# A change to a kernel

A Trainium2 kernel in raw Bass. Each change is traced through the code before it is run; then its result is given, and at the end why.

## The inputs

From the reference program:

~~~python
D_MODEL = 1024
BATCH = 1
SEQ = 1024
DEPTH = 1
MIX_WIDTH = D_MODEL
PLE_DIM = 256
DA_WIDTH = MIX_WIDTH // 2
DA_HEADS = 4
DA_V_DIM = DA_WIDTH // DA_HEADS
DA_HEAD_DIM = DA_V_DIM // 2
ROT_DIM = DA_HEAD_DIM // 4
ROPE_THETA = 500000.0
Q_BLOCK = 128
HG_WIDTH = MIX_WIDTH - DA_WIDTH
HG_HEADS = 4
HG_KEY_DIM = HG_WIDTH // HG_HEADS
HG_VAL_DIM = HG_WIDTH // HG_HEADS
CHUNK = 64
D_FF = 2816
CONV_WIDTH = 3
EPS = 1e-6
IN_SPLIT_SIZES = (
    DA_HEADS * 2 * DA_HEAD_DIM,
    DA_HEADS * 2 * DA_HEAD_DIM,
    DA_HEADS * DA_V_DIM,
    HG_HEADS * HG_KEY_DIM,
    HG_HEADS * HG_KEY_DIM,
    HG_HEADS * HG_KEY_DIM,
    HG_HEADS * HG_VAL_DIM,
    HG_HEADS * HG_VAL_DIM,
)
IN_COLS = sum(IN_SPLIT_SIZES)
IN_SPLIT_POINTS = tuple(int(c) for c in np.cumsum(IN_SPLIT_SIZES)[:-1])
HEAD_DIM = 64
CONV_HEADS = 4
ATTN_HEADS = 8
SGU_HEADS = 4
CONV_W = CONV_HEADS * HEAD_DIM
ATTN_W = ATTN_HEADS * HEAD_DIM
SGU_W = SGU_HEADS * HEAD_DIM
D_MIX = CONV_W + ATTN_W + SGU_W
def setup_inputs(seed=0):
    out = dict(first_inputs(seed))
    for name, value in second_inputs(seed + 1).items():
        if name != "x":
            out[name + "_2"] = value
    return out
def setup_inputs(seed=0):
    import zlib
    import numpy as np
    out = dict(_drawn_inputs(seed))
    spreads = {}
    factors = {'lam_q1': 64.0,
     'hg_lb_gamma': 3.104,
     'ffn_conv_b': 5.149,
     'norm_ple_g': 6.537,
     'q_norm_g_2': 5.144,
     'k_norm_g_2': 7.132,
     'sgu_norm_g_2': 6.376,
     'sgu_b_2': 4.696,
     'norm3_g_2': 36.358}
    for name, (base, spread) in spreads.items():
        noise = np.random.default_rng([zlib.crc32(name.encode()), seed]).standard_normal(out[name].shape)
        drawn = base * np.exp(spread * noise) if base else spread * noise
        out[name] = jnp.asarray(drawn.astype(out[name].dtype))
    for name, factor in factors.items():
        out[name] = (out[name] * factor).astype(out[name].dtype)
    return out
~~~

## The kernel

This version passes the check below. Parts that the changes do not touch are left out, as marked.

~~~python
from contextlib import ExitStack
import numpy as np
import concourse.bass as bass
from concourse import mybir
F32 = mybir.dt.float32
F32R = mybir.dt.float32r
I32 = mybir.dt.int32
ALU = mybir.AluOpType
ACT = mybir.ActivationFunctionType
AX_X = mybir.AxisListType.X
P = 128
T = 1024
HALF = 512
KT = 8
FT = 22
# ... lines 16 to 20 left out
HEADS = 4
LEVELS = 7
# ... lines 23 to 28 left out
for _name, _n in (("norm_mix", 8), ("norm_ffn", 8), ("norm_ple", 8), ("final", 8), ("norm1", 8),
                  ("norm2", 8), ("norm3", 8), ("conv_w0", FT), ("conv_w1", FT), ("conv_w2", FT),
# ... lines 31 to 60 left out
U_SU = U_CV1 + 3
U_OUT2 = U_SU + 2
U_F1 = []
U_F2 = []
_u = U_OUT2 + KT
# ... lines 66 to 84 left out
F_FF = F_MIX + KT
F_MIX2 = F_FF + FT
F_FF2 = F_MIX2 + KT
Q_MIX, Q_FFN, Q_PLE, Q_1, Q_2, Q_3 = range(0, 6 * KT, KT)
# ... lines 89 to 96 left out
def filling(u0, n, slots, nk=KT, first=0, end=None):
    steps = [(u, hf, k) for u in range(u0, u0 + n) for hf in range(2) for k in range(nk)][first:end]
# ... lines 99 to 113 left out
def bass_two_blocks(nc, io):
    ctx = ExitStack()
    with ctx:
        def at(name, cols, off, dt=F32, parts=P):
            shape = [parts, *cols] if isinstance(cols, tuple) else [parts, cols]
            return nc.alloc_sbuf_tensor_at(name, shape, dt, offset=SBUF_BASE + off)
        def sem(name):
            return ctx.enter_context(nc.semaphore(name))
        KB = 1024
        a_hi = at("a_hi", (KT, T), 0, F32R)
        a_lo = at("a_lo", (KT, T), 32 * KB, F32R)
        b_hi = at("b_hi", (KT, T), 64 * KB, F32R)
        b_lo = at("b_lo", (KT, T), 96 * KB, F32R)
        x = at("x", (KT, T), 128 * KB)
        mix = at("mix", (KT, T), 128 * KB)
# ... lines 129 to 132 left out
        TMP = 188 * KB
        pad_a = at("pad_a", (2, 1032), TMP)
        sq = at("sq", (2, 1032), TMP)
        c_buf = at("c_buf", T, TMP + 8256)
        ss = at("ss", T, TMP + 8256 + 4096)
        CST = TMP + 8256 + 8192
# ... lines 139 to 151 left out
        S0 = 64 * KB
# ... lines 153 to 156 left out
        dqs = [[at(f"dqs{m}_even", T, (152 + 4 * m) * KB, F32R) for m in range(2)],
               [at(f"dqs{m}_odd", T, TMP + 8256 + 4096 * m, F32R) for m in range(2)]]
        dkk = [[at(f"dkk{m}_even", T, S0 + (53 + 4 * m) * KB, F32R) for m in range(2)],
               [at(f"dkk{m}_odd", T, TMP + 4096 * m, F32R) for m in range(2)]]
# ... lines 161 to 175 left out
        hq = [at("hq_even", T, S0), at("hq_odd", T, TMP)]
        hz = [[at("hzf_even", T, S0 + 4 * KB), at("hzb_even", T, S0 + 8 * KB)],
              [at("hzf_odd", T, TMP + 4 * KB), at("hzb_odd", T, TMP + 8256 + 4096)]]
# ... lines 179 to 188 left out
        hmask = at("hmask", (LEVELS, P), TMP + 8256, I32)
        def decays(l):
            if l == 0:
                return hf_, 0
            return hdec, 2 * (T - (T >> (l - 1)))
        def strided(tile, first, *dims):
            whole = tile[:, :, :] if len(tile.shape) == 3 else tile[:, :]
            return bass.AP(tensor=whole.tensor, offset=first, ap=[whole.ap[0], *dims])
        def halves(tile, l, first, n):
            hs = 1 << l
            return strided(tile, first, [2 * hs, n // (2 * hs)], [T + hs, 2], [1, hs])
        sk = [at("sk_even", (2, T), S0), at("sk_odd", (2, T), 128 * KB)]
        sv = at("sv", T, S0 + 8 * KB)
        svt = at("svt", (KT, P), S0 + 12 * KB)
        sb = at("sb", (4, HALF), S0 + 16 * KB)
        sa = at("sa", (4, HALF), S0 + 24 * KB)
        srem = at("srem", (2, T + 8), S0 + 32 * KB)
        sw = at("sw", (4, HALF), S0 + 41 * KB)
        swt = at("swt", (4, HALF), S0 + 49 * KB)
        past = at("past", T, TMP)
        ctri = at("ctri", P, TMP + 4 * KB)
# ... lines 210 to 216 stand in the diff
        gmask = at("gmask", P, S0 + 35 * KB)
        p_raw = at("p_raw", (PT, T), S0 + 56 * KB)
        emb = [at(f"emb{k}", T, S0 + (4 * k if k < 6 else 8 + 4 * k) * KB) for k in range(KT)]
        fsq = at("fsq", (2, T), S0 + 40 * KB)
        fss = at("fss", (2, T), S0 + 48 * KB)
        ps = ctx.enter_context(nc.psum_tensor("ps", [P, 8, HALF], F32))
        def banks(a, n=2):
            return ps[:, a:a + n, :].rearrange("p a b -> p (a b)")
        x_back = nc.dram_tensor("x_back", (P, KT, T), F32, kind="Internal").ap()
        rope = nc.dram_tensor("rope", (3, 8, T), F32, kind="Internal").ap()
        param_in = sem("param_in")
        w_in = [sem(f"w_in{s}") for s in range(2)]
        w_hi_done = sem("w_hi_done")
        w_split = sem("w_split")
        acc_full = sem("acc_full")
        acc_free = sem("acc_free")
        x_in = [sem(f"x_in{k}") for k in range(KT)]
        x_out = sem("x_out")
# ... lines 235 to 276 left out
        mix_ready = sem("mix_ready")
# ... lines 278 to 309 left out
        gs_mm = sem("gs_mm")
        conv_done = sem("conv_done")
        act_done = sem("act_done")
        f_hi = sem("f_hi")
        f_lo = sem("f_lo")
# ... lines 315 to 326 left out
        g_done = sem("g_done")
# ... lines 328 to 333 left out
        def _(sp_):
# ... lines 335 to 384 left out
            def weights(name, u0, n, cols=(T, T), first=0):
# ... lines 386 to 391 left out
                with sp_.Fori(first, n // 2, 1) as i:
# ... lines 393 to 395 left out
            weights("w_mix", U_DA, U_OUT, first=(3 * HEADS + 4) // 2)
# ... lines 397 to 411 left out
            weights("w_mix2", U_SB, U_OUT2 - U_SB)
            weights("w_out2", U_OUT2, KT)
# ... lines 414 to 422 left out
        def _(pool):
# ... lines 424 to 430 left out
            def split(u0, n, cols=(T, T)):
                def one_unit(u, s, turn, first):
                    if not first:
                        pool.wait_ge(w_in[s], 16 * (turn + 1))
# ... lines 435 to 438 left out
                    nc.gpsimd.tensor_tensor(w_lo[:, s, 0:cols[s]], w_raw[:, s, 0:cols[s]],
                                            w_hi[:, s, 0:cols[s]].bitcast(F32), ALU.subtract).then_inc(w_split, 1)
# ... lines 441 to 461 left out
        def _(pe):
            mm = nc.tensor.matmul
            def k_step(u, hf, k, s, hi, lo, nk, bank=None, free=None):
                bank = hf if bank is None else bank
                if k == 0 and hf == 0:
                    pe.wait_ge(w_split, u + 1)
                if k == 0 and free is not None:
                    pe.wait_ge(acc_free, free)
                elif k == 0 and bank == hf and not (isinstance(u, int) and half_no(u, hf) <= 2):
                    pe.wait_ge(acc_free, half_no(u, hf) - 2)
                cols = slice(hf * HALF, hf * HALF + HALF)
                wh, wl = w_hi[:, s, k * P:(k + 1) * P], w_lo[:, s, k * P:(k + 1) * P]
                mm(ps[:, bank, :], wh, hi[:, k, cols], start=(k == 0), stop=False)
                mm(ps[:, bank, :], wh, lo[:, k, cols], start=False, stop=False)
                last = mm(ps[:, bank, :], wl, hi[:, k, cols], start=False, stop=(k == nk - 1))
                if k == nk - 1:
                    last.then_inc(acc_full, 1)
                return last
            def gemm_half(u, hf, s, hi, lo, nk, wait_k=None, first=0, end=None):
                for k in range(first, nk if end is None else end):
                    if wait_k:
                        wait_k(k)
                    k_step(u, hf, k, s, hi, lo, nk)
            def fill(slot):
                for u, hf, k in slot:
                    k_step(u, hf, k, u % 2, a_hi, a_lo, KT)
            def fill_out(slot):
                for u, hf, k in slot:
                    if u == U_OUT and hf == 0:
                        pe.wait_ge(f_lo, F_MIX + k + 1)
                    j = u - U_OUT
                    if k == 0 and j == 1:
                        pe.wait_ge(mix_ready, 2 * HEADS - 1)
                    free = half_no(u, hf) - (4 if 0 < j < 7 else 2)
                    k_step(u, hf, k, u % 2, a_hi, a_lo, HEADS, out_bank(j, hf), free)
            def gated_half(u, hf, k):
# ... lines 498 to 505 left out
                last = mm(ps[:, hf, :], wl, mg_hi[k][:, cols], start=False, stop=(k == HEADS - 1))
                if k == HEADS - 1:
                    last.then_inc(acc_full, 1)
            def gemm(u, s, hi, lo, nk, wait_k=None):
                gemm_half(u, 0, s, hi, lo, nk, wait_k)
                gemm_half(u, 1, s, hi, lo, nk)
            def gemm_loop(u0, n, hi, lo, nk, wait_k=None, first=0):
                with pe.Fori(first, n // 2, 1) as i:
                    for s in range(2):
                        gemm(u0 + 2 * i + s, s, hi, lo, nk, wait_k if s == 0 else None)
            def down_loop(u0, n, f):
                for hf in range(2):
                    for k in range(n - 1):
                        if hf == 0:
                            pe.wait_ge(f_lo, f - n + k + 1)
                        k_step(u0, hf, k, 0, b_hi, b_lo, n)
                pe.wait_ge(f_lo, f)
                for hf in range(2):
                    k_step(u0, hf, n - 1, 0, b_hi, b_lo, n)
                for hf in range(2):
                    for k in range(n):
                        k_step(u0 + 1, hf, k, 1, b_hi, b_lo, n, 2 + hf)
                gemm_loop(u0, KT, b_hi, b_lo, n, first=1)
            def st_sums(src, rhs, ncol, first=0, more=False):
                for c in range(KT):
                    last = mm(ps[:, 7, first + c * ncol:first + (c + 1) * ncol], src[:, c * P:(c + 1) * P],
                              rhs, start=True, stop=True)
                if not more:
                    last.then_inc(st_sum, 1)
            def st_bcast(n, ncol, bank, first=0, more=False):
                pe.wait_ge(st_inv, n + 1)
                rows_ = P // ncol
                for c in range(KT):
                    for j in range(ncol):
                        at_ = first + ncol * c + j
                        lhs = sm[:, 3, at_:at_ + 1].to_broadcast([P, rows_])
                        last = mm(ps[rows_ * j:rows_ * (j + 1), bank + c // 4, (c % 4) * P:(c % 4 + 1) * P],
                                  lhs, ident[:, :], start=True, stop=True)
                if not more:
                    last.then_inc(st_bc, 1)
            def transposes(src, bank, done):
                for c in range(KT):
                    last = nc.tensor.transpose(ps[:, bank + c // 4, (c % 4) * P:(c % 4 + 1) * P],
                                               src[:, c * P:(c + 1) * P], ident[:, :])
                last.then_inc(done, 1)
            def normed_unit(n, q0, u0, ss_count):
                gemm_half(u0, 0, 0, a_hi, a_lo, KT, lambda k: pe.wait_ge(h_lo, q0 + k + 1))
                pe.wait_ge(ss_ready, ss_count)
                st_sums(ss, one, 1)
                gemm_half(u0, 1, 0, a_hi, a_lo, KT)
# ... lines 556 to 561 left out
            for k in range(KT):
                pe.wait_ge(h_lo, k + 1)
                for u in range(2):
                    for hf in range(2):
                        k_step(u, hf, k, u, a_hi, a_lo, KT, 2 * u + hf)
            pe.wait_ge(ss_ready, KT)
            st_sums(ss, one, 1)
            for k in range(2):
                k_step(2, 0, k, 0, a_hi, a_lo, KT, 4)
            st_bcast(N_MIX, 1, 5)
            for k in range(2, KT):
                k_step(2, 0, k, 0, a_hi, a_lo, KT, 4)
            def scores(h, qt, m):
# ... lines 575 to 581 left out
                for hf in range(2):
                    last = mm(ps[:, 2 + 2 * m + hf, :], dqz[m][:, t], dkl[h % 2][:, hf * HALF:(hf + 1) * HALF],
                              start=False, stop=True)
                last.then_inc(scored, 1)
            def turn_weights(h, qt, r):
# ... lines 587 to 590 left out
                for c in range(4):
                    last = nc.tensor.transpose(ps[:, 6, c * P:(c + 1) * P],
                                               de0[:, g % 2, (4 * r + c) * P:(4 * r + c + 1) * P],
                                               ident[:, :])
                last.then_inc(w_tr, 1)
            def weigh(h, qt):
# ... lines 597 to 599 left out
                for c in range(KT):
                    if c % 4 == 0:
                        pe.wait_ge(wt_ready, 2 * g + c // 4 + 1)
                    last = mm(ps[:, 7, (qt % 4) * P:(qt % 4 + 1) * P], dvt[:, c, :],
                              dwt[:, c // 4, (c % 4) * P:(c % 4 + 1) * P], start=(c == 0),
                              stop=(c == KT - 1))
                last.then_inc(o_mm, 1)
# ... lines 607 to 610 left out
            gemm_half(U_DA + 2, 1, (U_DA + 2) % 2, a_hi, a_lo, KT)
# ... lines 612 to 614 left out
            for t in (1, 0):
                for hf in range(2):
                    last = mm(ps[:, 2 + 2 * t + hf, :], swapm[:, :], dq[0][:, t, hf * HALF:(hf + 1) * HALF],
                              start=True, stop=True)
                last.then_inc(swapped, 1)
            pe.wait_ge(qk_ready, 1)
            values_turned(0)
            for h in range(HEADS):
# ... lines 623 to 627 left out
                for qt in range(KT):
# ... lines 629 to 644 left out
                    if qt == 1 and h:
                        pe.wait_ge(mix_ready, h)
# ... lines 647 to 657 left out
            for h in range(HEADS):
# ... lines 659 to 661 left out
                gemm_half(u + 3, 0, (u + 3) % 2, a_hi, a_lo, KT)
                pe.wait_ge(o_sq, HEADS + h)
                st_sums(hkd_flat if h else ang, one, 1)
                gemm_half(u + 3, 1, (u + 3) % 2, a_hi, a_lo, KT)
                gemm_half(u + 4, 0, (u + 4) % 2, a_hi, a_lo, KT)
# ... lines 667 to 670 left out
                for c in range(KT):
                    last = mm(ps[:, 4 + c // 4, (c % 4) * P:(c % 4 + 1) * P], hatt[:, c * P:(c + 1) * P],
                              hq[h % 2][:, c * P:(c + 1) * P], start=True, stop=True)
                last.then_inc(lvl_mm, 1)
                gemm_half(u + 4, 1, (u + 4) % 2, a_hi, a_lo, KT)
                pe.wait_ge(q_first, h + 1)
                pe.wait_ge(v_ready, HEADS + h + 1)
                for l in range(LEVELS):
                    for g in range(2):
# ... lines 680 to 684 left out
                        for c in range(4 * g, 4 * g + 4):
                            last = mm(ps[:, (4, 2)[l % 2] + g, (c % 4) * P:(c % 4 + 1) * P],
                                      hkd[:, c, :], halves(hqd, l, c * P, P), start=True,
                                      stop=True)
                        last.then_inc(lvl_mm, 1)
                        add(slots[i])
                pe.wait_ge(decayed, 14 * h + 14)
                for d in range(2):
# ... lines 693 to 702 left out
                    for c in range(KT):
                        last = mm(ps[:, 4 + c // 4, (c % 4) * P:(c % 4 + 1) * P], hkd[:, c, :],
                                  hvt[:, c, :], start=True, stop=True)
                    last.then_inc(kv_mm, 1)
                    add(slots[2 * LEVELS + 2 * d + 1])
                pe.wait_ge(state_ready, 2 * h + 2)
                pe.wait_ge(mix_ready, HEADS + h)
                if h + 1 == HEADS:
                    pe.wait_ge(acc_free, half_no(U_OUT + 5, 1))
                for c in range(KT):
# ... lines 713 to 718 left out
                    for n, (lhs, rhs) in enumerate(parts):
                        last = mm(ps[:, 6 + c // 4, (c % 4) * P:(c % 4 + 1) * P], lhs, rhs,
                                  start=(n == 0), stop=(n == len(parts) - 1))
                last.then_inc(ho_mm, 1)
            tail = out_tail()
            fill_out(tail[0])
            pe.wait_ge(o_sq, 2 * HEADS)
            st_sums(hkd_flat, one, 1)
            fill_out(tail[1])
            st_bcast(N_HG + HEADS - 1, 1, 4)
            fill_out(tail[2])
            pe.wait_ge(f_lo, F_MIX + KT - 1)
            for hf in range(2):
                for k in range(HEADS - 1):
                    gated_half(U_OUTH, hf, k)
            pe.wait_ge(f_lo, F_MIX + KT)
            for hf in range(2):
                gated_half(U_OUTH, hf, HEADS - 1)
            for u in range(U_OUTH + 1, U_OUTH + KT):
# ... lines 738 to 748 stand in the diff
                    normed_unit(N_FFN, Q_FFN, U_GU[0], Q_FFN + KT)
                    gemm(U_GU[0] + 1, 1, a_hi, a_lo, KT)
                    gemm_loop(U_GU[0], 2 * n, a_hi, a_lo, KT, first=1)
                else:
                    gemm_loop(U_GU[gi], 2 * n, a_hi, a_lo, KT)
                f += n
                down_loop(U_DN[gi], n, f)
            def embedding(n, q0, u0, turn):
                per = KT // NE
                for v in range(NE):
                    u = u0 + v
                    pe.wait_ge(w_split, u + 1)
                    for t in range(per):
                        for hf in range(2):
                            e = 2 * (per * v + t) + hf
                            if e >= 3:
                                pe.wait_ge(e_out, 2 * KT * turn + e - 2)
                            elif turn:
                                pe.wait_ge(e_out, 2 * KT)
                            c = slice(hf * HALF, (hf + 1) * HALF)
                            for k in range(PT):
                                if e == 0:
                                    pe.wait_ge(p_lo, 2 * turn + k + 1)
                                w = slice((PT * t + k) * P, (PT * t + k + 1) * P)
                                out = ps[:, 2 + e % 3, :]
                                mm(out, w_hi[:, u % 2, w], b_hi[:, 6 + k, c], start=(k == 0), stop=False)
                                mm(out, w_hi[:, u % 2, w], b_lo[:, 6 + k, c], start=False, stop=False)
                                last = mm(out, w_lo[:, u % 2, w], b_hi[:, 6 + k, c], start=False,
                                          stop=(k == PT - 1))
                            if t < per - 1 or hf == 0:
                                last.then_inc(e_mm, 1)
                    last.then_inc(acc_full, 2)
# ... lines 781 to 785 left out
                gemm_loop(u0 + NE, KT, a_hi, a_lo, KT)
            embedding(N_PLE, Q_PLE, U_PLE, 0)
            gemm_half(U_SB, 0, 0, a_hi, a_lo, KT, lambda k: pe.wait_ge(h_lo, Q_1 + k + 1))
# ... lines 789 to 791 left out
            gemm_half(U_SB, 1, 0, a_hi, a_lo, KT)
            st_bcast(N_1, 1, 5)
            for c in range(KT):
                last = mm(ps[:, 2 + c // 4, (c % 4) * P:(c % 4 + 1) * P], sm[:, 0, c:c + 1].to_broadcast([P, P]),
                          ident[:, :], start=True, stop=True)
            last.then_inc(st_bc, 1)
# ... lines 798 to 806 left out
            def turn(p, n, hh):
# ... lines 808 to 811 left out
                for b in range(w // P):
                    last = nc.tensor.transpose(ps[:, 6, b * P:(b + 1) * P],
                                               sw[:, 2 * (s % 2) + hh, b * P:(b + 1) * P], ident[:, :])
                last.then_inc(sw_tr, 1)
            def values(p, n):
# ... lines 817 to 821 left out
                for b in range(w // P):
                    for hh in range(2):
                        r = slice(64 * hh, 64 * hh + 64)
                        last = mm(ps[r, 7, (j % 4) * P:(j % 4 + 1) * P], svt[:, k0 // P + b, r],
                                  swt[:, 2 * (s % 2) + hh, b * P:(b + 1) * P], start=(masked and b == 0),
                                  stop=((j < 4 or not masked) and b == w // P - 1), skip_group_check=True)
                last.then_inc(so_mm, 2)
            gemm(U_SB + 1, 1, a_hi, a_lo, KT)
            for p in range(HEADS):
                u = U_SB + 3 * p
                gemm_half(u + 2, 0, (u + 2) % 2, a_hi, a_lo, KT)
# ... lines 833 to 841 left out
                gemm_half(u + 2, 1, (u + 2) % 2, a_hi, a_lo, KT, end=3)
                st_bcast(N_QK + p, 2, 4, 0, True)
                st_bcast(N_QK + p, 2, 2, 16)
                gemm_half(u + 2, 1, (u + 2) % 2, a_hi, a_lo, KT, first=3)
# ... lines 846 to 851 left out
                for n in range(NSEG + 2):
# ... lines 853 to 858 left out
                    for hh in range(2):
                        if 1 <= n <= NSEG:
                            turn(p, n - 1, hh)
                        if n <= NSEG:
                            fill(slots[2 * n + hh])
            def proj(u, hf):
                gemm_half(u, hf, u % 2, a_hi, a_lo, KT)
# ... lines 866 to 868 left out
            def gate_mix(j):
                pe.wait_ge(gt_ready, 2)
                if j:
                    pe.wait_ge(g_done, 2)
                for hh in range(2):
                    for c in range(KT):
                        last = mm(ps[:, 4 + 2 * hh + c // 4, (c % 4) * P:(c % 4 + 1) * P], gvt[:, j, c, :],
                                  gw[:, 2 * j + hh, :], start=True, stop=True)
                last.then_inc(gs_mm, 1)
            for j in range(2):
                gemm(U_SV + j, (U_SV + j) % 2, a_hi, a_lo, KT)
            proj(U_CV1, 0)
            pe.wait_ge(so_out, 2 * HEADS)
            pe.wait_ge(g_sq, 2)
            st_sums(c_buf, blk2, 2, 0, True)
            st_sums(ss, blk2, 2, 16)
            proj(U_CV1, 1)
            proj(U_CV1 + 1, 0)
            st_bcast(N_SG, 2, 4, 0, True)
            st_bcast(N_SG, 2, 2, 16)
            proj(U_CV1 + 1, 1)
            gate_transposes(0, 6)
            proj(U_CV1 + 2, 0)
            gate_transposes(1, 2)
            proj(U_CV1 + 2, 1)
            pe.wait_ge(gw_ready, 1)
            gate_mix(0)
# ... lines 896 to 902 stand in the diff
                    normed_unit(N_2, Q_2, U_F1[0], Q_2 + KT)
                    gemm(U_F1[0] + 1, 1, a_hi, a_lo, KT)
                    gemm_loop(U_F1[0], n, a_hi, a_lo, KT, first=1)
                else:
                    gemm_loop(U_F1[gi], n, a_hi, a_lo, KT)
                f += n
                down_loop(U_F2[gi], n, f)
            embedding(N_3, Q_3, U_PLE2, 1)
        @block.vector
        def _(dve):
            tt = nc.vector.tensor_tensor
            ts = nc.vector.tensor_scalar
            stt = nc.vector.scalar_tensor_tensor
            steps = [0]
            def step(ins):
                ins.then_inc(dve_step, 1)
                steps[0] += 1
                dve.wait_ge(dve_step, steps[0])
# ... lines 921 to 924 left out
            def leave(u, dst, first=0, bank=0):
                for hf in range(2):
                    dve.wait_ge(acc_full, half_no(u, hf))
                    tt(dst[:, first + hf * HALF:first + (hf + 1) * HALF], ps[:, bank + hf, :],
                       rstd[:, hf * HALF:(hf + 1) * HALF], ALU.mult).then_inc(acc_free, 1)
            def leave_half(u, hf, dst, bank=None):
                dve.wait_ge(acc_full, half_no(u, hf))
                tt(dst[:, hf * HALF:(hf + 1) * HALF], ps[:, hf if bank is None else bank, :], rstd[:, hf * HALF:(hf + 1) * HALF],
                   ALU.mult).then_inc(acc_free, 1)
            def evict(slot, u0, dsts):
                for u, hf in finished(slot):
                    leave_half(u, hf, dsts[u - u0])
            def prep(q, k, gain, xk):
                dve.wait_ge(h_hi, q + k + 1)
                stt(a_lo[:, k, :], xk, gain, a_hi[:, k, :].bitcast(F32), ALU.mult,
                    ALU.subtract).then_inc(h_lo, 1)
# ... lines 941 to 966 left out
            step(tt(dcol("g0", 0, 8), col("gamma0", 0, 8), dcol("lb", 0, 8), ALU.subtract))
            tt(dcol("g1", 0, 8), col("gamma1", 0, 8), dcol("lb", 0, 8), ALU.subtract).then_inc(g_ready, 1)
            def table(n, off):
# ... lines 970 to 972 left out
                step(ts(w, w, MAGIC, None, ALU.subtract))
# ... lines 974 to 988 left out
            step(stt(dcol("neg_lam"), dcol("lame", 1), LAMBDA_INIT, dcol("lame", 0), ALU.subtract,
                     ALU.subtract))
# ... lines 991 to 996 left out
            for k in range(KT):
                dve.wait_ge(x_in[k], 16)
                dve.wait_ge(h_hi, k + 1)
                stt(a_lo[:, k, :], x[:, k, :], col("norm_mix", k), a_hi[:, k, :].bitcast(F32), ALU.mult,
                    ALU.subtract).then_inc(h_lo, 1)
# ... lines 1002 to 1006 left out
            leave(U_DA, dq[0][:, 1, :])
            leave(U_DA + 1, dq[0][:, 0, :], 0, 2)
            leave_half(U_DA + 2, 0, dv[:, :], 4)
            dve.wait_ge(cs_in, 128)
            leave_half(U_DA + 2, 1, dv[:, :])
# ... lines 1012 to 1044 left out
            def low(h, t, m):
# ... lines 1046 to 1048 left out
                ins = tt(dkl[h % 2][r, :] if t else dqs[h % 2][m][o, :], dq[h % 2][r, t, :], hi, ALU.subtract)
                if m:
                    ins.then_inc(qk_low, 1)
            def da_norm(h, bank):
                dve.wait_ge(st_bc, N_DA + h + 1)
                stt(mix[:, h, :], mix[:, h, :], dcol("subln"), banks(bank), ALU.mult,
                    ALU.mult).then_inc(mix_ready, 1)
# ... lines 1056 to 1101 left out
            def hg_norm(h, bank):
                dve.wait_ge(st_bc, N_HG + h + 1)
                step(stt(mix[:, HEADS + h, :], mix[:, HEADS + h, :], col("hgn"), banks(bank), ALU.mult,
                         ALU.mult))
                dve.wait_ge(silu_done, h + 1)
                tt(mix[:, HEADS + h, :], mix[:, HEADS + h, :], hg[:, :], ALU.mult).then_inc(mix_ready, 1)
            def mix_low(k, lo, hi):
                dve.wait_ge(f_hi, F_MIX + k + 1)
                tt(lo, mix[:, k, :], hi.bitcast(F32), ALU.subtract).then_inc(f_lo, 1)
# ... lines 1111 to 1116 left out
            for h in range(HEADS):
# ... lines 1118 to 1128 left out
                def decay_pairs(l):
                    src, first = decays(l)
                    dst, to = decays(l + 1)
                    n = T >> (l + 1)
                    step(tt(strided(dst, to, [n, 2], [1, n]), strided(src, first, [2 * n, 2], [2, n]),
                            strided(src, first + 1, [2 * n, 2], [2, n]), ALU.mult))
# ... lines 1135 to 1143 left out
                leave_half(u + 3, 0, hv[:, :])
# ... lines 1145 to 1150 left out
                leave_half(u + 3, 1, hv[:, :])
                if h == 0:
                    da_norm(HEADS - 1, 6)
                else:
                    hg_norm(h - 1, 6)
                    dve.wait_ge(mix_ready, HEADS + h)
                leave_half(u + 4, 0, hg[:, :])
# ... lines 1158 to 1161 left out
                leave_half(u + 4, 1, hg[:, :])
                dve.wait_ge(q_first, h + 1)
                def decay(l, g):
                    hs, n = 1 << l, HALF >> (l + 1)
                    src, first = decays(l)
                    nb = T >> l
                    at_ = first + g * (nb // 2)
# ... lines 1169 to 1197 left out
                for d in range(2):
                    n = 2 * h + d
                    dve.wait_ge(kv_mm, n + 1)
                    far, first = decays(LEVELS)
                    order = range(KT) if d == 0 else range(KT - 1, -1, -1)
                    order = list(order)
                    for a, c in zip(order[:-1], order[1:]):
                        kv = ps[:, 4 + a // 4, (a % 4) * P:(a % 4 + 1) * P]
                        dst = hk[:, d, c * P:(c + 1) * P]
                        if a == order[0]:
                            ins = nc.vector.tensor_copy(dst, kv)
                        else:
                            ins = stt(dst, hk[:, d, a * P:(a + 1) * P],
                                      far[:, first + KT * d + a:first + KT * d + a + 1], kv, ALU.mult, ALU.add)
                        if c == order[-1]:
                            ins.then_inc(state_ready, 1)
                        else:
                            step(ins)
                    if d == 0:
                        leaves(slots[2 * LEVELS + 1] + slots[2 * LEVELS + 2])
                leaves(slots[2 * LEVELS + 3])
            tail = out_tail()
            add_part(tail[0])
            st_inverse(N_HG + HEADS - 1, 8, 1.0 / P)
            add_part(tail[1])
# ... lines 1223 to 1242 stand in the diff
                    add_to_x(u0 + k, k)
                    dve.wait_ge(acc_free, half_no(u0 + k, 1))
                    prep(q, k, col(gain, k), x[:, k, :])
            def down(u0, last, q=0, gain=None, turn=0):
                if not last:
                    add_to_x(u0, 0)
                    add_to_x(u0 + 1, 1, bank=2)
                    with dve.Fori(2, KT, 1) as i:
                        for hf in range(2):
                            dve.wait_ge(acc_full, half_no(u0 + i, hf))
                            xk = x[:, bass.ds(i, 1), hf * HALF:(hf + 1) * HALF].rearrange("p a b -> p (a b)")
                            tt(xk, ps[:, hf, :], xk, ALU.add).then_inc(acc_free, 1)
                    return
                add_to_x(u0, 0)
                step(nc.vector.memset(ss[:, :], 0.0))
                for k in range(KT):
                    if k:
                        add_to_x(u0 + k, k, bank=2 if k == 1 else 0)
                    dve.wait_ge(acc_free, half_no(u0 + k, 1))
                    prep(q, k, col(gain, k), x[:, k, :])
                    if 1 <= k <= PT:
                        split_embedding(turn, k - 1)
# ... lines 1265 to 1276 left out
            def hidden_tile(u, s, f, fi):
                if not (isinstance(fi, int) and fi < 2):
                    dve.wait_ge(f_lo, f - 1)
                leave(u, pad_a[:, s, :], 1)
# ... lines 1281 to 1290 left out
                leave(u + 1, pad_a[:, s, :], 1)
# ... lines 1292 to 1294 left out
            def remainder(f, s, j, first):
                dve.wait_ge(f_hi, f + 1)
                lo = b_lo[:, bass.ds(j, 1), :].rearrange("p a b -> p (a b)")
                hi = b_hi[:, bass.ds(j, 1), :].rearrange("p a b -> p (a b)").bitcast(F32)
                tt(lo, pad_a[:, s, first:first + T], hi, ALU.subtract).then_inc(f_lo, 1)
            def split_embedding(turn, k):
                dve.wait_ge(p_hi, 2 * turn + k + 1)
                tt(b_lo[:, 6 + k, :], p_raw[:, k, :], b_hi[:, 6 + k, :].bitcast(F32),
                   ALU.subtract).then_inc(p_lo, 1)
# ... lines 1304 to 1317 left out
            def final_low(k):
                dve.wait_ge(h_hi, Q_1 + k + 1)
                stt(a_lo[:, k, :], x[:, k, :], dcol("fin_n1", k), a_hi[:, k, :].bitcast(F32), ALU.mult,
                    ALU.subtract).then_inc(h_lo, 1)
# ... lines 1322 to 1325 left out
            def embedding(u0, turn, rs):
                if turn == 0:
                    step(nc.vector.memset(fss[:, :, :], 0.0))
                dve.wait_ge(rstd_ready, rs)
                dve.wait_ge(ss_ready, Q_PLE + KT if turn == 0 else Q_3 + KT)
                dve.wait_ge(e_out, 2 * KT * (turn + 1))
                for k in range(KT):
                    leave(u0 + NE + k, pad_a[:, 0, :])
                    for hf in range(2):
                        c = slice(hf * HALF, (hf + 1) * HALF)
                        dve.wait_ge(pg_sig, 2 * (KT * turn + k) + hf + 1)
# ... lines 1337 to 1343 left out
                    dve.wait_ge(x_done, KT * turn + k + 1)
                    if turn == 0:
# ... lines 1346 to 1365 left out
            leave(U_SB, sk[0][:, 0, :])
# ... lines 1367 to 1370 left out
            def remains(p, n, hh):
# ... lines 1372 to 1377 left out
                first = 1.0 if masked else srem[:, hh, top:top + 1]
                also = past[:, T - w:T] if masked else past[:, 0:w]
                nc.vector.tensor_tensor_scan(srem[:, hh, top - w:top][:, ::-1],
                                             sb[:, 2 * (s % 2) + hh, 0:w][:, ::-1], also[:, ::-1], first,
# ... lines 1382 to 1397 left out
            leave(U_SB + 1, sk[0][:, 1, :])
            for p in range(HEADS):
                u = U_SB + 3 * p
                n = N_QK + p
                leave_half(u + 2, 0, sv[:, :])
                st_inverse(n, 32, 1.0 / 64)
                dve.wait_ge(st_bc, n + 1)
                for t, gain in enumerate((dcol("qn"), col("kn"))):
                    stt(sk[p % 2][:, t, :], sk[p % 2][:, t, :], gain, banks(4 - 2 * t), ALU.mult,
                        ALU.mult).then_inc(qk2_ready, 1)
                leave_half(u + 2, 1, sv[:, :])
# ... lines 1409 to 1422 left out
            def short_conv(j):
# ... lines 1424 to 1428 left out
                tt(mix[:, j, :], cc[:, 0, :], cc[:, 2, :], ALU.mult).then_inc(mix_ready, 1)
                dve.wait_ge(mix_ready, 2 * HEADS + j + 1)
            def gate_bias(j):
                dve.wait_ge(gs_mm, j + 1)
                for hh in range(2):
                    r = slice(64 * hh, 64 * hh + 64)
                    tt(chunks(mix[r, 6 + j, :], P), banks(4 + 2 * hh)[r, :].rearrange("p (n t) -> p n t", t=P),
                       gb[r, j, :].rearrange("p (o t) -> p o t", o=1).to_broadcast([64, KT, P]),
                       ALU.add).then_inc(g_done, 1)
            def gate(j):
                dve.wait_ge(g_done, 2 * j + 2)
                dve.wait_ge(gelu_done, j + 3)
                tt(mix[:, 6 + j, :], mix[:, 6 + j, :], gu[:, j, :], ALU.mult).then_inc(mix_ready, 1)
            dve.wait_ge(so_out, 2 * HEADS)
            step(nc.vector.memset(cp[:, 0:2], 0.0))
            leave(U_SV, gv[:, 0, :])
            short_conv(0)
            leave(U_SV + 1, gv[:, 1, :])
            leave(U_CV1, cc[:, 0, :])
            st_inverse(N_SG, 32, 1.0 / 64)
            leave_half(U_CV1 + 1, 0, cc[:, 1, :])
            dve.wait_ge(gate_in, 48)
            tt(gw[:, :, :], gw[:, :, :], gmask[:, :].rearrange("p (o t) -> p o t", o=1)
               .to_broadcast([P, 4, P]), ALU.mult).then_inc(gw_ready, 1)
            dve.wait_ge(st_bc, N_SG + 1)
            for j in range(2):
                stt(gv[:, j, :], gv[:, j, :], col("sgu_g", j), banks(4 - 2 * j), ALU.mult,
                    ALU.mult).then_inc(gn_ready, 1)
            leave_half(U_CV1 + 1, 1, cc[:, 1, :])
            leave(U_CV1 + 2, cc[:, 2, :])
            gate_bias(0)
            short_conv(1)
# ... lines 1461 to 1469 stand in the diff
            def hidden2(u, s, f, fi):
                if not (isinstance(fi, int) and fi < 2):
                    dve.wait_ge(f_lo, f - 1)
                if not (isinstance(fi, int) and fi < 1):
                    dve.wait_ge(fx_ready, FT + fi)
                leave(u, c_buf[:, :])
                dve.wait_ge(acc_free, half_no(u, 1))
                stt(pad_a[:, s, 0:T], c_buf[:, :], 0.0, c_buf[:, :], ALU.max, ALU.mult).then_inc(fx_ready, 1)
                dve.wait_ge(fx_ready, FT + fi + 1)
            fi = 0
            for gi, n in enumerate(GROUPS2):
                def pair2(i):
                    for s in range(2):
                        t = fi + 2 * i + s
                        hidden2(U_F1[gi] + 2 * i + s, s, F_FF2 + t, t)
                        remainder(F_FF2 + t, s, 2 * i + s, 0)
                if gi == 0:
                    pair2(0)
# ... lines 1488 to 1494 left out
        def _(act):
            def av(out, in_, f, **kw):
                return nc.scalar.activation(out, in_, f, **kw)
# ... lines 1498 to 1509 left out
            def prep(q, k, gain, xk):
                av(a_hi[:, k, :], xk, ACT.Copy, scale=gain).then_inc(h_hi, 1)
# ... lines 1512 to 1517 left out
            def keep_rstd(bc):
                act.wait_ge(st_bc, bc)
                av(rstd[:, :], banks(5), ACT.Copy).then_inc(rstd_ready, 1)
# ... lines 1521 to 1526 left out
            for k in range(KT):
                act.wait_ge(x_in[k], 16)
                prep(Q_MIX, k, col("norm_mix", k), x[:, k, :])
                if k < 2:
                    act.wait_ge(w_in[k], 16)
                    av(w_hi[:, k, :], w_raw[:, k, :], ACT.Copy).then_inc(w_hi_done, 1)
# ... lines 1533 to 1551 left out
            def turned(h, qt, r):
# ... lines 1553 to 1556 left out
                av(dwt[:, r, :], ps[:, 6, :], ACT.Copy).then_inc(wt_ready, 1)
                if r == 1 and qt in (3, 7):
                    act.wait_ge(o_mm, g + 1)
                    hf = qt // 4
                    av(mix[:, h, hf * HALF:(hf + 1) * HALF], ps[:, 7, :], ACT.Copy).then_inc(o_out, 1)
            def high_q(h, m):
                act.wait_ge(qk_ready, 2 * h + 2)
                r = slice(64 * m, 64 * m + 64)
                ins = av(dqs[h % 2][m][r, :], dq[h % 2][r, 0, :], ACT.Copy)
                if m:
                    ins.then_inc(qk_high, 1)
            def high_k(h, m):
                act.wait_ge(qk_ready, 2 * h + 1)
                r, o = slice(64 * m, 64 * m + 64), slice(64 * (1 - m), 64 * (1 - m) + 64)
                av(dkk[h % 2][m][o, :], dq[h % 2][r, 1, :], ACT.Copy)
                ins = av(dkk[h % 2][m][r, :], dq[h % 2][r, 1, :], ACT.Copy)
                if m:
                    ins.then_inc(qk_high, 1)
            def value_rows(h):
# ... lines 1576 to 1578 left out
                av(dvt[:, :, :], banks(4).rearrange("p (c e) -> p c e", c=KT), ACT.Copy).then_inc(v_ready, 1)
# ... lines 1580 to 1583 left out
            for h in range(HEADS):
# ... lines 1585 to 1604 left out
                av(ang[:, :], mix[:, h, :], ACT.Square).then_inc(o_sq, 1)
            act.dma_start(hmask[:, :, :], io["hmask"]).then_inc(hmask_in, 16)
            def mix_high(k, hi):
                act.wait_ge(mix_ready, k + 1)
                act.wait_ge(acc_full, half_no(U_OUT - 1, 1))
                av(hi, mix[:, k, :], ACT.Copy).then_inc(f_hi, 1)
            for h in range(HEADS):
# ... lines 1612 to 1619 left out
                av(hvt[:, :, :], banks(2).rearrange("p (c e) -> p c e", c=KT), ACT.Copy).then_inc(v_ready, 1)
                for l in range(LEVELS):
                    for g in range(2):
# ... lines 1623 to 1626 left out
                        hs = 1 << l
                        av(hkd_flat[:, g * HALF:(g + 1) * HALF].rearrange("p (n h t) -> p n h t", h=2, t=hs),
                           halves(hk, l, g * HALF, HALF), ACT.Copy).then_inc(k_joined, 1)
                        i = 2 * l + g
                        if h + 1 == HEADS and i < HEADS:
                            mix_high(i, a_hi[:, i, :])
                        elif h + 1 == HEADS and 6 <= i <= 8:
                            mix_high(i - 2, mg_hi[i - 6][:, :])
                for d in range(2):
                    act.wait_ge(kd_tr, 2 * h + d + 1)
                    if d:
                        act.wait_ge(kv_mm, 2 * h + 1)
                    av(hkd[:, :, :], banks(2).rearrange("p (c e) -> p c e", c=KT),
                       ACT.Copy).then_inc(kdt_ready, 1)
                act.wait_ge(acc_free, half_no(u + 4, 1))
                av(hg[:, :], hg[:, :], ACT.Silu).then_inc(silu_done, 1)
                act.wait_ge(ho_mm, h + 1)
                av(mix[:, HEADS + h, :], banks(6), ACT.Copy).then_inc(ho_out, 1)
# ... lines 1645 to 1656 stand in the diff
                    act.wait_ge(acc_free, half_no(u0 + k, 1))
                    prep(q, k, col(gain, k), x[:, k, :])
            def high(f, s, j, first, fx):
                until(fx_ready, fx)
                av(b_hi[:, bass.ds(j, 1), :].rearrange("p a b -> p (a b)"), pad_a[:, s, first:first + T],
                   ACT.Copy).then_inc(f_hi, 1)
            def round_embedding(turn):
                act.wait_ge(p_in, 16 * (turn + 1))
                for k in range(PT):
                    av(b_hi[:, 6 + k, :], p_raw[:, k, :], ACT.Copy).then_inc(p_hi, 1)
            mix_high(KT - 1, mg_hi[3][:, :])
            preps(Q_FFN, U_OUTH, "norm_ffn")
            st_sqrt(N_FFN, 8)
            keep_rstd(N_FFN + 1)
            fi = 0
            for gi, n in enumerate(GROUPS1):
                with act.Fori(0, n // 2, 1) as i:
                    for s in range(2):
# ... lines 1675 to 1681 left out
            def final_high(k):
                av(a_hi[:, k, :], x[:, k, :], ACT.Copy, scale=dcol("fin_n1", k)).then_inc(h_hi, 1)
            def embedding(u0, turn, n):
                for e in range(2 * KT):
# ... lines 1686 to 1691 left out
                    else:
                        act.wait_ge(e_mm, (KT - 1) * (2 * turn + e // KT) + e % KT + 1)
                    ins = av(emb[k][:, c], ps[:, 2 + e % 3, :], ACT.Copy)
                    ins.then_inc(e_out, 1)
                    if e % KT == KT - 1:
                        act.wait_ge(e_out, 2 * KT * turn + e + 1)
                        act.sem_inc(acc_free, 2)
                keep_rstd(n + 1)
                for k in range(KT):
# ... lines 1701 to 1704 left out
                    if turn == 0 and k == KT - 1:
                        for j in range(3):
                            final_high(j)
                    act.wait_ge(x_done, KT * turn + k + 1)
                    if turn:
# ... lines 1710 to 1721 left out
            for k in range(KT):
                act.wait_ge(xf_ready, k + 1)
                act.dma_start(x_back[:, k, :], x[:, k, :]).then_inc(x_out, 16)
            def betas(p, n, hh, rest):
# ... lines 1726 to 1729 left out
                if rest:
# ... lines 1731 to 1738 left out
            def turned_weights(p, n, hh):
# ... lines 1740 to 1744 left out
                av(swt[:, 2 * (s % 2) + hh, 0:w], ps[:, 6, 0:w], ACT.Copy).then_inc(swt_ready, 1)
            def out_rows(p, n):
                j, _, _, masked = SEGS[n]
                if j % 4 == 3 and (j < 4 or not masked):
                    act.wait_ge(so_mm, 2 * (NSEG * p + n) + 2)
                    c = slice(j // 4 * HALF, (j // 4 + 1) * HALF)
                    av(mix[:, 2 + p, c], ps[:, 7, :], ACT.Copy).then_inc(so_out, 1)
# ... lines 1752 to 1757 left out
            for p in range(HEADS):
                st_sqrt(N_QK + p, 32)
                act.wait_ge(x_out, 16 * KT)
                for n in range(NSEG + 2):
# ... lines 1762 to 1764 left out
                    if n == 0:
                        act.wait_ge(sv_tr, p + 1)
                        av(svt[:, :, :], banks(6).rearrange("p (c e) -> p c e", c=KT),
                           ACT.Copy).then_inc(sv_ready, 1)
# ... lines 1769 to 1777 left out
                    if n == 10 and p + 1 < HEADS:
                        square(p + 1, 0)
                if p + 1 < HEADS:
                    square(p + 1, 1)
            act.wait_ge(so_out, 2 * HEADS)
            act.dma_start(gw[:, :, :], io["gw"]).then_inc(gate_in, 16)
            act.dma_start(gb[:, :, :], io["gb"]).then_inc(gate_in, 16)
            act.dma_start(gmask[:, :], io["gmask"]).then_inc(gate_in, 16)
            for j in range(2):
                act.wait_ge(acc_free, half_no(U_SV + j, 1))
                av(gv[:, j, :], gv[:, j, :], ACT.Gelu).then_inc(gelu_done, 1)
                act.wait_ge(gelu_done, j + 1)
                act.wait_ge(st_sum, N_SG)
                av((c_buf, ss)[j][:, :], gv[:, j, :], ACT.Square).then_inc(g_sq, 1)
            st_sqrt(N_SG, 32)
            for j in range(2):
                act.wait_ge(g_tr, j + 1)
                av(gvt[:, j, :, :], banks(6 - 4 * j).rearrange("p (c e) -> p c e", c=KT),
                   ACT.Copy).then_inc(gt_ready, 1)
# ... lines 1797 to 1803 stand in the diff
            fi = 0
            for gi, n in enumerate(GROUPS2):
                with act.Fori(0, n // 2, 1) as i:
                    for s in range(2):
                        t = fi + 2 * i + s
                        high(F_FF2 + t, s, 2 * i + s, 0, FT + t + 1)
                fi += n
            round_embedding(1)
            preps(Q_3, U_F2[-1], "norm3")
            embedding(U_PLE2, 1, N_3)
def constants():
    f = np.float32
    ident = np.eye(P, dtype=f)
    cst = np.zeros((P, 8), f)
    cst[:, 0] = 1.0
    cst[:64, 1] = 1.0
    cst[64:, 2] = 1.0
    half = 8
# ... lines 1822 to 1838 left out
def kernel(**inputs):
# ... lines 1840 to 1855 left out
    vecs = {
        "norm_mix": cols(v["norm_mix_g"], 8), "norm_ffn": cols(v["norm_ffn_g"], 8),
        "norm_ple": cols(v["norm_ple_g"], 8), "final": cols(v["final_norm_g"], 8),
        "norm1": cols(v["norm1_g_2"], 8), "norm2": cols(v["norm2_g_2"], 8),
# ... lines 1860 to 1910 left out
~~~

## The check

Each version is built for the chip and then run in the instruction-level simulator with its race detector on. The run must end, and the outputs must be finite and agree with the reference within bounds. A version can fail by a data race, a semaphore race, a deadlock, NaN or inf, wrong values, a read of memory that it has not written, or a refusal by the build. The simulator fills memory that was never written with NaN and refuses most reads of bytes that still belong to an earlier tile.

## Change 1, to the kernel above

~~~diff
--- before.py
+++ after.py
@@ -210,7 +210,7 @@
         cc = at("cc", (3, T), S0)
         cp = at("cp", T + 8, S0 + 12 * KB)
         gv = at("gv", (2, T), S0 + 20 * KB)
-        gu = at("gu", (2, T), S0 + 40 * KB)
+        gu = at("gu", (2, T), TMP)
         gvt = at("gvt", (2, KT, P), S0 + 48 * KB)
         gw = at("gw", (4, P), S0 + 32 * KB)
         gb = at("gb", (2, P), S0 + 34 * KB)
@@ -738,11 +738,6 @@
                 for hf in range(2):
                     for k in range(HEADS):
                         gated_half(u, hf, k)
-            def mixed_out(u0, f0):
-                gemm_half(u0, 0, 0, b_hi, b_lo, KT, lambda k: pe.wait_ge(f_lo, f0 + k + 1))
-                gemm_half(u0, 1, 0, b_hi, b_lo, KT)
-                gemm(u0 + 1, 1, b_hi, b_lo, KT)
-                gemm_loop(u0, KT, b_hi, b_lo, KT, first=1)
             f = F_FF
             for gi, n in enumerate(GROUPS1):
                 if gi == 0:
@@ -896,7 +891,16 @@
             gemm(U_SU, U_SU % 2, a_hi, a_lo, KT)
             gate_mix(1)
             gemm(U_SU + 1, (U_SU + 1) % 2, a_hi, a_lo, KT)
-            mixed_out(U_OUT2, F_MIX2)
+            for hf in range(2):
+                for k in range(KT - 1):
+                    if hf == 0:
+                        pe.wait_ge(f_lo, F_MIX2 + k + 1)
+                    k_step(U_OUT2, hf, k, 0, b_hi, b_lo, KT)
+            pe.wait_ge(f_lo, F_MIX2 + KT)
+            for hf in range(2):
+                k_step(U_OUT2, hf, KT - 1, 0, b_hi, b_lo, KT)
+            gemm(U_OUT2 + 1, 1, b_hi, b_lo, KT)
+            gemm_loop(U_OUT2, KT, b_hi, b_lo, KT, first=1)
             f = F_FF2
             for gi, n in enumerate(GROUPS2):
                 if gi == 0:
@@ -1223,20 +1227,16 @@
             hg_norm(HEADS - 1, 4)
             add_part(tail[2])
             mix_low(KT - 1, mg_lo[3][:, :], mg_hi[3][:, :])
-            def split_mix(f0, m0):
-                dve.wait_ge(mix_ready, m0 + KT)
-                for k in range(KT):
-                    dve.wait_ge(f_hi, f0 + k + 1)
-                    tt(b_lo[:, k, :], mix[:, k, :], b_hi[:, k, :].bitcast(F32),
-                       ALU.subtract).then_inc(f_lo, 1)
+            def rest(k):
+                dve.wait_ge(f_hi, F_MIX2 + k + 1)
+                tt(b_lo[:, k, :], mix[:, k, :], b_hi[:, k, :].bitcast(F32), ALU.subtract).then_inc(f_lo, 1)
             def add_to_x(u, k, old=None, bank=0):
                 for hf in range(2):
                     c = slice(hf * HALF, (hf + 1) * HALF)
                     dve.wait_ge(acc_full, half_no(u, hf))
                     tt(x[:, k, c], ps[:, bank + hf, :], x[:, k, c] if old is None else old[:, c],
                        ALU.add).then_inc(acc_free, 1)
-            def out_projection(u0, f0, m0, turn, q, gain):
-                split_mix(f0, m0)
+            def out_projection(u0, turn, q, gain):
                 step(nc.vector.memset(ss[:, :], 0.0))
                 for k in range(KT):
                     dve.wait_ge(x_in[k], 16 * turn)
@@ -1461,9 +1461,15 @@
             leave(U_SU, gu[:, 0, :])
             gate_bias(1)
             gate(0)
-            leave(U_SU + 1, gu[:, 1, :])
+            rest(0)
+            rest(1)
+            leave_half(U_SU + 1, 0, gu[:, 1, :])
+            for k in range(2, KT - 1):
+                rest(k)
+            leave_half(U_SU + 1, 1, gu[:, 1, :])
             gate(1)
-            out_projection(U_OUT2, F_MIX2, 2 * HEADS - 4, 3, Q_2, "norm2")
+            rest(KT - 1)
+            out_projection(U_OUT2, 3, Q_2, "norm2")
             st_inverse(N_2, 8, 1.0 / T)
             dve.wait_ge(ss_ready, Q_2 + KT)
             dve.wait_ge(rstd_ready, 5)
@@ -1645,12 +1651,13 @@
                 act.wait_ge(ho_out, h + 1)
                 av(hkd_flat, mix[:, HEADS + h, :], ACT.Square).then_inc(o_sq, 1)
             st_sqrt(N_HG + HEADS - 1, 8)
-            def split_mix(f0, m0, source):
-                act.wait_ge(mix_ready, m0 + KT)
+            def rounded(first, last, m):
+                act.wait_ge(mix_ready, m)
+                for k in range(first, last):
+                    av(b_hi[:, k, :], mix[:, k, :], ACT.Copy).then_inc(f_hi, 1)
+            def load_x(source):
                 for k in range(KT):
-                    av(b_hi[:, k, :], mix[:, k, :], ACT.Copy).then_inc(f_hi, 1)
-                for k in range(KT):
-                    act.wait_ge(f_lo, f0 + k + 1)
+                    act.wait_ge(f_lo, F_MIX2 + k + 1)
                     act.dma_start(x[:, k, :], source[:, k, :]).then_inc(x_in[k], 16)
             def preps(q, u0, gain):
                 for k in range(KT):
@@ -1797,7 +1804,12 @@
             for j in range(2):
                 act.wait_ge(acc_free, half_no(U_SU + j, 1))
                 av(gu[:, j, :], gu[:, j, :], ACT.Gelu).then_inc(gelu_done, 1)
-            split_mix(F_MIX2, 2 * HEADS - 4, x_back)
+                if j == 0:
+                    rounded(0, 6, 2 * HEADS + 2)
+                    rounded(6, 7, 2 * HEADS + 3)
+                else:
+                    rounded(7, 8, 2 * HEADS + 4)
+            load_x(x_back)
             preps(Q_2, U_OUT2, "norm2")
             st_sqrt(N_2, 8)
             keep_rstd(N_2 + 1)
~~~

### Trace

1. Hunks, in order.
 - `gu` moves from S0+40 KB to TMP (188 KB, 8192 bytes).
 - The PE helper `mixed_out` is removed.
 - Inline PE steps for `U_OUT2` replace it: banks 0 and 1, k 0..6 for both halves, then k = 7, with waits on `f_lo`.
 - DVE `split_mix` becomes `rest(k)`, losing `dve.wait_ge(mix_ready, m0 + KT)`. `out_projection` loses its split.
 - DVE order is now `gate(0)`, `rest(0)`, `rest(1)`, half 0 of `U_SU + 1`, `rest(2..6)`, half 1, `gate(1)`, `rest(7)`.
 - ACT `split_mix` becomes `rounded` and `load_x`, interleaved with the two Gelu calls.

2. Address map. `b_hi[k]` is at 64+4k KB and `b_lo[k]` at 96+4k KB.
 - Over `b_hi`: `cc` 64–76 (k 0..2), `cp` 76–80 KB plus 32 bytes (k 3, 4), `gv` 84–92 (k 5, 6).
 - Over `b_lo`: `gw` 96–98, `gb` 98–99, `gmask` 99–99.5 (all k = 0), `gvt` 112–120 (k 4, 5).
 - The old `gu` at 104–112 was `b_lo` k 2, 3. That explains the move, since `rest(2)` now runs while `gu` is live.

3. Is TMP free for `gu`? Its 8192 bytes fit inside `pad_a`'s 8256, below `c_buf`. `past` and `ctri` lie there, used in the attention part. DVE waits `so_out` for 2 * HEADS = 8 before this phase, and PE and ACT work for the last head feeds that count. The next printed writer of `pad_a` is `hidden2`, after the projection. `g_sq` uses `c_buf` and `ss`, outside the range. The middle of `short_conv` is left out, but it is DVE work before `leave(U_SU, ...)`. Printed lines show no clash.

4. `mix_ready` counts. Eight come from the first block, `short_conv(0)` gives 9 and `short_conv(1)` 10, `gate(0)` 11, `gate(1)` 12. `rounded(0, 6, 10)` reads mix 0, 1 (conv) and 2..5, which ACT wrote and waited for with `act.wait_ge(so_out, 2 * HEADS)`. `rounded(6, 7, 11)` reads `gate(0)`'s mix 6, and `rounded(7, 8, 12)` reads mix 7. The values are right.

5. May ACT overwrite `b_hi` 0..6 that early? The last `cc` read is `tt(mix[:, j, :], cc[:, 0, :], cc[:, 2, :], ...)`, which gives count 10. `cp` feeds that chain. PE's transposes of `gv` are covered by `act.wait_ge(g_tr, j + 1)` with j = 1. ACT's own Square of `gv` gave `g_sq`, on which PE waited before the sums that lead to `g_tr`. These writes are ordered.

6. Deadlock? `U_OUT2` hf 0, k 0 needs `acc_free` at `half_no(U_SU + 1, 0)`, given after `rest(1)`. `rest(0)` needs `f_hi` F_MIX2+1, which ACT gives after Gelu j = 0 and count 10; both precede it. A middle trip, `rest(6)`, needs F_MIX2+7, hence count 11 from the earlier `gate(0)`. PE hf 1, k 0 needs half 1 of `U_SU + 1`, evicted after `rest(6)`; PE finished that unit beforehand, so `acc_full` is there. ACT j = 1 waits the same half, then `gate(1)` gets `gelu_done` 4, count 12 follows, `f_hi` reaches F_MIX2+8, and `rest(7)` ends it. There is no cycle.

7. PSUM. Groups hf 0 and hf 1 are open together, in banks 0 and 1. The Trainium skill's PSUM page makes `first_mm` clear only its own bank, so neither spoils the other. Each has `start` at k = 0 and `stop` at k = 7, and the last gives `acc_full` in half order. The old bank contents were evicted, as both `acc_free` waits show.

8. `load_x`. x[k] and mix[k] share bytes. Each DMA waits `f_lo` F_MIX2+k+1, so `rest(k)` has read mix[k], and it had waited for ACT's copy. No mix[k] is written later.

9. `b_lo` writes, k 1..7. The `gvt` bytes (4, 5) were read by PE in `gate_mix(0)` and `gate_mix(1)`, and `gate_bias(1)` waits `gs_mm` 2. `gw` inside k = 0 has the same `gs_mm` 2 wait, and `gmask` was read before `gw_ready`.

10. `gb` inside k = 0. `gb[:, 1, :]` is at 98.5–99 KB, inside `b_lo[:, 0, :]`. Its readers are the two `tt` of `gate_bias(1)`, giving `g_done` 3 and 4. Which wait stands before `rest(0)` overwrites it? `gate(0)` waits `g_done` for 2 and `gelu_done` for 3; the former covers only `gate_bias(0)`. `rest(0)` waits `f_hi` F_MIX2+1, which hangs on `mix_ready` 10 and on `acc_free` of `U_SU`, both given before `gate_bias(1)`. The first wait on `g_done` 4 is in `gate(1)`, seven instructions or more later. Before the change, that wait and the removed `mix_ready` 12 stood ahead of every `b_lo` write.

11. Does queue order suffice? The Trainium skill calls VectorE strict FIFO and says an op starts after the pipe empties, but calls that gap no visibility fence; it says a same-engine read-after-write needs a semaphore and does not state the rule for a write after a read. On silicon the values would very likely stay right. This kernel nonetheless waits on its own counters for exactly this hazard: `dve.wait_ge(mix_ready, HEADS + h)` before `hg` is rewritten, `dve.wait_ge(mix_ready, 2 * HEADS + j + 1)` ending `short_conv`, and `dve.wait_ge(f_lo, f - 1)` before `pad_a` is rewritten. No printed line rewrites bytes just read by the same engine without such a chain. `rest(0)` is the exception.

12. Other candidates. `rest(0)` and `rest(1)` read mix that the `short_conv` waits settle. F32R outputs and operands keep their old types and memories. `rest`, `rounded`, `load_x` and the inline PE steps replace every use of the removed helpers that is printed.

13. Weighing. Values, counts, PE order and progress hold. The one access without a semaphore is `rest(0)`'s write over `gb[:, 1, :]` against the reads of `gate_bias(1)`. It is unordered on every schedule if the detector counts accesses of one engine's pipeline, and harmless if FIFO order is accepted for a write after a read. The kernel's own waits lean towards the former. The forecast is a data race there, with a real chance of passing.

Verdict before the run: it fails with a data race (chance of passing: 45 in 100).

### Result

The version failed with a data race.

~~~text
RaceCondition: Single-core race (core 0)
WRITE(b_lo_52) without proper synchronization with prior op READ(gb_148) which is DVE instruction #1430, but this WRITE is only synchronized with DVE instructions through #1429.
Prior Instruction I-15407 : DVE TensorTensor wait:S[gs_mm]>=2 out=[dt.float32@mix_54_set+7168:[[8192, 64], [1, 1024]]] in=[dt.float32@ps_set+2048:[[4096, 64], [1, 1024]], dt.float32@gb_148_set+128:[[256, 64], [0, 8], [1, 128]]] op=AluOpType.add  update:S[g_done]++1
Current Instruction I-15413 : DVE TensorTensor wait:S[f_hi]>=31 out=[dt.float32r@b_lo_52_set:[[8192, 128], [1, 1024]]] in=[dt.float32@mix_54_set:[[8192, 128], [1, 1024]], dt.float32@b_hi_51_set:[[8192, 128], [1, 1024]]] op=AluOpType.subtract  update:S[f_lo]++1
~~~

## Trying a fix

Step 10 found this fault. The prior read, `gb_148_set+128` with `S[gs_mm]>=2`, is `gate_bias(1)`'s first `tt`, DVE instruction #1430. The current write is `rest(0)`'s `b_lo_52`, ordered only through #1429. The repair needs `g_done` at 4, covering both halves' reads, before `rest(0)`.

~~~diff
--- before.py
+++ after.py
@@ -1462,4 +1462,5 @@
             gate_bias(1)
             gate(0)
+            dve.wait_ge(g_done, 4)
             rest(0)
             rest(1)
~~~

The new wait covers both reads of `gb[:, 1, :]`, and no later increment of `g_done` is printed. Both increments come from `tt` instructions queued earlier on the same engine, after `gs_mm` 2, so no cycle arises. The other `b_lo` rows lie off `gb`, and `mix_ready` 10, 11 and 12 keep their order. The remaining risk is a race that the first one hid, such as one over the moved `gu` or in the interleaved `rounded` writes; it looks small. Chance of passing: 88 in 100.

The patched version passed the check.

The run confirms that `rest(0)` was the one access the check refused, and it shows neither the race feared over the moved `gu` nor one in the `rounded` writes; the patched version was not run on a chip. The patch cures the fault with a real wait. It gives up starting `rest(0)` before both adds complete, and keeps the rest of the change. Putting the wait directly after `gate_bias(1)` would serve too.

## Why change 1 failed

The rule that decides the case comes from the message: DVE queue order does not count for a write after a read, so the completion of the read must be waited for. In the passing kernel `gate(1)`'s `g_done` wait came before `split_mix`, and the `mix_ready` 12 wait at the head of `split_mix` came before its first write of `b_lo`.

On a chip (not run) harm is unlikely: the skill calls VectorE strict FIFO, and the other `gate_bias(1)` add and `gate(0)`'s multiply stand between the two. Here the message is stricter than the skill.

The trace in hindsight. The forecast was right, by the real cause. Step 10 decided it, and its account of the `g_done` counts holds. The result settles step 11's doubt: the detector does not accept DVE queue order for a write after a read. The pass of the patched version bears out steps 3 and 6 in the simulator, on `gu`'s new place and on progress. Step 3 rested partly on left-out lines inside `short_conv`.

To carry over. When a rewrite starts overwriting an aliased buffer earlier in place of one late wait, list every tile under the new destination and find, for each last reader, a wait or an explicit drain before the write, direct or through a chain of semaphores, that can pass only once that reader has completed, same-engine readers included.
